# A change to a kernel

A Trainium2 kernel in raw Bass. Each change is traced through the code before it is run; then its result is given, and at the end why.

## The inputs

From the reference program:

~~~python
D_MODEL = 1024
BATCH = 1
SEQ = 512
DEPTH = 1
CHUNK = 64
Q_BLOCK = 128
EPS = 1e-6
H_A = 4
DH_A = 64
W_A = H_A * 2 * DH_A
H_B = 8
DH_B = 64
W_B = H_B * DH_B
H_I = 4
D_I = 64
TOPK_MAX = 256
N_MEM = 256
H_X = 4
DH_X = D_MODEL // H_X
N_GROUPS = 4
EXP_PER_GROUP = 8
N_EXPERTS = N_GROUPS * EXP_PER_GROUP
TOP_K_INNER = 2
D_EXPERT = 512
MOE_BLOCK = 256
IN_WIDTHS = (H_A * 2 * DH_A, H_A * 2 * DH_A, H_A * 2 * DH_A, H_B * DH_B, DH_B, DH_B, H_I * D_I, D_I, H_I)
D_IN = sum(IN_WIDTHS)
IN_SPLITS = tuple(sum(IN_WIDTHS[:i + 1]) for i in range(len(IN_WIDTHS) - 1))
kernel_name = "hybrid_diff_dsa_hiermoe_block"
_drawn_inputs = setup_inputs
def setup_inputs(seed: int = 0) -> dict:
    key = jax.random.key(seed)
    ks = jax.random.split(key, 32)
    def nrm(k, shape, scale):
        return jax.random.normal(k, shape, jnp.float32) * scale
    def gain(k, shape):
        return 1.0 + 0.02 * jax.random.normal(k, shape, jnp.float32)
    L, D = DEPTH, D_MODEL
    return {
        "x": nrm(ks[0], (BATCH, SEQ, D), 1.0),
        "mem": nrm(ks[1], (BATCH, N_MEM, D), 1.0),
        "mix_norm": gain(ks[2], (L, D)),
        "w_in": nrm(ks[3], (L, D, D_IN), D ** -0.5),
        "lam_q1": nrm(ks[4], (L, DH_A), 0.1),
        "lam_k1": nrm(ks[5], (L, DH_A), 0.1),
        "lam_q2": nrm(ks[6], (L, DH_A), 0.1),
        "lam_k2": nrm(ks[7], (L, DH_A), 0.1),
        "diff_subln": gain(ks[8], (L, 2 * DH_A)),
        "w_branch_a": nrm(ks[9], (L, W_A, D), W_A ** -0.5),
        "w_branch_b": nrm(ks[10], (L, W_B, D), W_B ** -0.5),
        "w_gate": nrm(ks[11], (L, D, 2 * D), D ** -0.5),
        "b_gate": nrm(ks[12], (L, 2 * D), 0.02),
        "w_out": nrm(ks[13], (L, D, D), D ** -0.5),
        "cross_norm": gain(ks[14], (L, D)),
        "mem_norm": gain(ks[15], (L, D)),
        "w_cq": nrm(ks[16], (L, D, D), D ** -0.5),
        "w_ckv": nrm(ks[17], (L, D, 2 * D), D ** -0.5),
        "w_co": nrm(ks[18], (L, D, D), D ** -0.5),
        "ffn_norm": gain(ks[19], (L, D)),
        "w_group": nrm(ks[20], (L, D, N_GROUPS), D ** -0.5),
        "b_group": nrm(ks[21], (L, N_GROUPS), 0.01),
        "w_router": nrm(ks[22], (L, D, N_EXPERTS), D ** -0.5),
        "b_router": nrm(ks[23], (L, N_EXPERTS), 0.01),
        "w1": nrm(ks[24], (L, N_EXPERTS, D, D_EXPERT), D ** -0.5),
        "w3": nrm(ks[25], (L, N_EXPERTS, D, D_EXPERT), D ** -0.5),
        "w2": nrm(ks[26], (L, N_EXPERTS, D_EXPERT, D), D_EXPERT ** -0.5),
        "final_norm": gain(ks[27], (D,)),
    }
def setup_inputs(seed=0):
    import zlib
    import numpy as np
    out = dict(_drawn_inputs(seed))
    spreads = {}
    factors = {'lam_q2': 2.759,
     'b_gate': 4.429,
     'cross_norm': 6.169,
     'mem_norm': 8.0,
     'b_group': 56.736,
     'b_router': 33.808,
     'final_norm': 9.706,
     'ffn_norm': 8.0}
    for name, (base, spread) in spreads.items():
        noise = np.random.default_rng([zlib.crc32(name.encode()), seed]).standard_normal(out[name].shape)
        drawn = base * np.exp(spread * noise) if base else spread * noise
        out[name] = __import__('jax').numpy.asarray(drawn.astype(out[name].dtype))
    for name, factor in factors.items():
        out[name] = (out[name] * factor).astype(out[name].dtype)
    return out
~~~

## The kernel

This version passes the check below. Parts that the changes do not touch are left out, as marked.

~~~python
import math
import concourse.bass as bass
from concourse import mybir
EPS = 1e-6
D = 1024
SEQ = 512
P = 128
KT = D // P
TT = SEQ // P
CHUNK = 64
H_A, DH_A = 4, 64
H_B, DH_B = 8, 64
H_I, D_I = 4, 64
K_SEL = min(256, SEQ // 4)
N_MEM = 256
MT = N_MEM // P
H_X = 4
DH_X = D // H_X
NG, EPG = 4, 8
NE = NG * EPG
DE = 512
BLK = 64
TOPK = 2
MAX_OVER = SEQ * TOPK // (BLK + 1) + 1
N_BLOCKS = -(-(NE + MAX_OVER + 1) // 2) * 2
NQ = N_BLOCKS // 2
NOQ = NQ - NE // 2
NONE_AT = 2048
LAMBDA_INIT = 0.8 - 0.6 * math.exp(-0.3 * 0)
BIG = 1e30
TAKEN = -3e38
NROUND = K_SEL // 8
C_QA, C_KA, C_VA = 0, 512, 1024
C_QB, C_KB, C_VB = 1536, 2048, 2112
C_QI, C_KI, C_WI = 2176, 2432, 2496
def build(nc, x, mem, mix_norm, w_in, lam_q1, lam_k1, lam_q2, lam_k2, diff_subln, w_branch_a, w_branch_b,
# ... lines 37 to 39 left out
    ACT, ALU, AX = mybir.ActivationFunctionType, mybir.AluOpType, mybir.AxisListType
    sbuf_at = [-(-nc.sbuf_base // 32) * 32]
    def region(nbytes):
        start = sbuf_at[0]
        sbuf_at[0] += -(-nbytes // 32) * 32
        return start
    def at(name, shape, dtype, start, offset=0):
        return nc.alloc_sbuf_tensor_at(name, shape, dtype, offset=start + offset)
    KB = 1024
    R_RAW = region(48 * KB)
    R_W = region(32 * KB)
    R_A = region(32 * KB)
    R_B = region(32 * KB)
    R_C = region(41 * KB)
    R_H = region(16 * KB)
    R_S = region(8 * KB - 1200)
    WORK1, DIST, ZERO = R_S, R_S + KB, R_S + 3 * KB
    small_at = [4 * KB]
    WCH = 2048
# ... lines 59 to 61 left out
    E_SLOTS = [R_A, R_RAW + 32 * KB, R_B, R_RAW, R_RAW + 16 * KB, R_W, R_W + 16 * KB, R_B + 16 * KB, R_A + 16 * KB]
    NS = len(E_SLOTS)
# ... lines 64 to 76 left out
    oT_lo = at("oT_lo", [P, KT, SEQ], f32r, R_B, 16 * KB)
    vbwi = at("vbwi", [DH_B + H_I, SEQ], f32, R_B)
    qaT = at("qaT", [P, H_A, SEQ], f32, R_C)
    kaT = at("kaT", [P, H_A, SEQ], f32, R_C, 8 * KB)
# ... lines 81 to 98 left out
    RT = 1988
# ... lines 100 to 108 left out
    XT = [at(f"XT{b}", [P, KT, P], f32, R_C, (24, 8)[b] * KB) for b in (0, 1)]
    sg = at("sg", [P, DE], f32, R_C, 20 * KB)
    Hs = at("Hs", [P, DE], f32, R_C, 22 * KB)
    HT = at("HT", [P, 4, P], f32, R_C, 28 * KB)
# ... lines 113 to 115 left out
    S = at("S", [P, SEQ], f32r, R_C, 39 * KB)
# ... lines 117 to 144 left out
    sbuf = [[at(f"s{a}{m}", [P, SEQ], f32, R_RAW, (32, 36, 24)[a] * KB + 2 * KB * m) for m in (0, 1)]
            for a in range(3)]
# ... lines 147 to 150 left out
    def small(name, shape, dtype=f32):
        n = 4
        for s in shape[1:]:
            n *= s
        t = at(name, shape, dtype, R_S, small_at[0])
        small_at[0] += -(-n // 32) * 32
        assert small_at[0] <= 8 * KB - 1200, small_at
        return t
# ... lines 159 to 197 left out
    def rview(*shape):
        n = 1
        for s in shape:
            n *= s
        v = rt[:, rt_at[0]:rt_at[0] + n]
        rt_at[0] += n
        assert rt_at[0] <= RT
        return v if len(shape) == 1 else v.rearrange("p (a b) -> p a b", b=shape[1])
    rview(64)
    r_iota, r_iotam = rview(NE), rview(NE)
# ... lines 208 to 217 left out
    xrows = nc.dram_tensor("xrows", (SEQ, D), f32).ap()
    ps = [nc.alloc_psum_tensor(f"ps{b}", [P, 512], f32) for b in range(8)]
# ... lines 220 to 228 left out
    def fm_chunk(src, c0):
        chunks.append((256, [(src[:, :, c0:c0 + 256], 0, KT, 0, 256)]))
        return len(chunks) - 1
    def tm_chunks(src, c0):
        for half in (0, 1):
            chunks.append((512, [(src[:, 4 * half:4 * half + 4, c0:c0 + 512], 0, 4, 0, 512)]))
        return len(chunks) - 2
    chunks.append((128, [(win[:, :, c:c + 64], 0, KT, o, 64) for o, c in ((0, C_KB), (64, C_KI))]))
    CH_K = 0
    chunks.append((68, [(win[:, :, C_VB:C_VB + 64], 0, KT, 0, 64), (win[:, :, C_WI:C_WI + 4], 0, KT, 64, 4)]))
    CH_VBWI = 1
    CH_QI = fm_chunk(win, C_QI)
    CH_QA = [fm_chunk(win, C_QA + 256 * j) for j in (0, 1)]
    CH_KA = [fm_chunk(win, C_KA + 256 * j) for j in (0, 1)]
    CH_VA = tm_chunks(win, C_VA)
    CH_QB = [fm_chunk(win, C_QB + 256 * j) for j in (0, 1)]
    CH_G = [fm_chunk(wg, 256 * j) for j in range(8)]
    CH_BR = []
    for j in range(4):
        chunks.append((256, [(wa[:, :, 256 * j:256 * j + 256], 0, 4, 0, 256),
                             (wb[:, :, 256 * j:256 * j + 256], 4, 8, 0, 256)]))
        CH_BR.append(len(chunks) - 1)
    CH_WO = [tm_chunks(wo, 512 * n) for n in (0, 1)]
    CH_CK = [fm_chunk(wckv, 256 * j) for j in range(4)]
    CH_CV = [tm_chunks(wckv, D + 512 * n) for n in (0, 1)]
    CH_CQ = [fm_chunk(wcq, 256 * j) for j in range(4)]
    CH_CO = [tm_chunks(wco, 512 * n) for n in (0, 1)]
    NCH = len(chunks)
    RING = 3
    raw_dmas = [0] * RING
    raw_need = []
    for n, (_, parts) in enumerate(chunks):
        raw_dmas[n % RING] += len(parts)
        raw_need.append(16 * raw_dmas[n % RING])
    def chunk_cols(n):
        ncol, parts = chunks[n]
        return ncol * max(k1 for _, _, k1, _, _ in parts)
    A_UNITS = [("A", qt, hd) for qt in range(TT) for hd in range(H_A)]
    B_UNITS = [("B", qt, pair) for qt in range(TT) for pair in range(H_B // 2)]
    UNITS = A_UNITS + B_UNITS
    steps = [("norm", "x"), ("cols",), ("split", 0)]
    steps += [("xT", k) for k in range(KT)] + [("split", 1)]
    def fm(n, js=(0, 1)):
        for j in js:
            steps.append(("fm", n, j))
        if n + 2 < NCH:
            steps.append(("split", n + 2))
    def tm(n, kind, between=()):
        steps.append(("tm", n, kind, 0))
        steps.append(("split", n + 2))
        steps.extend(between)
        steps.append(("tm", n, kind, 1))
        steps.extend([("tmout", n, kind)])
        if n + 3 < NCH:
            steps.append(("split", n + 3))
    fm(CH_K, (0,))
    steps.append(("vbwi",))
    steps.append(("split", CH_VBWI + 2))
    steps += [("fm", CH_QI, 0), ("vbwiT",), ("fm", CH_QI, 1), ("split", CH_QI + 2), ("lambda",)]
    selecting = [("index", qt, hd) for qt in range(1, TT) for hd in range(H_I)]
    selecting += [("topk", qt, r) for qt in range(1, TT) for r in range(NROUND)]
    def select(n=2):
        steps.extend(selecting[:n])
        del selecting[:n]
    for n in CH_QA + CH_KA:
        for j in (0, 1):
            steps.append(("fm", n, j))
            if j == 1:
                steps.append(("split", n + 2))
            select(4 if selecting[0][:2] != ("topk", 2) else 3)
    steps.append(("tm", CH_VA, "va", 0))
    select(5)
    steps += [("split", CH_VA + 2), ("score", 0), ("score", 1), ("tm", CH_VA, "va", 1)]
    select(5)
    steps += [("tmout", CH_VA, "va"), ("split", CH_VA + 3)]
    steps += [("exp", 0), ("exp", 1), ("score", 2)]
    for n in CH_QB:
        steps.append(("fm", n, 0))
        if n == CH_QB[1]:
            steps.append(("fin", 0))
        select(2)
        steps.append(("fm", n, 1))
        steps.append(("split", n + 2))
        select(2)
    gate_tiles = [(CH_G[g // 2], g % 2) for g in range(2 * KT)]
    for u in range(len(UNITS)):
        steps.append(("tr", u))
        if u + 1 < len(UNITS):
            steps.append(("fin", u + 1))
        if u + 3 < len(UNITS):
            _, qt, _ = UNITS[u + 3]
            assert not any(q <= qt for _, q, _ in selecting) or UNITS[u + 3][0] == "A"
            steps.append(("score", u + 3))
        if u + 2 < len(UNITS):
            steps.append(("exp", u + 2))
        if u % 4 == 0 and u:
            steps.append(("split", CH_G[u // 4 - 1] + 2))
        if u < 2 * len(gate_tiles):
            n, j = gate_tiles[u // 2]
            steps.append(("fm" if u % 2 else "fm_half", n, j))
        steps.append(("av", u))
        if u < 2 * TT or u >= len(A_UNITS):
            select(1)
        if u == len(UNITS) - 2:
            steps.append(("yanorm",))
    n = CH_BR[0]
    steps += [("sigmoid", 0), ("merge_b", n, 0)] + [("yT", "a", j) for j in range(4)] + [("merge_b", n, 1)]
    steps += [("split", CH_G[-1] + 2)] + [("sigmoid", i) for i in range(1, KT // 2)]
    for n in CH_BR:
        for j in (0, 1):
            steps += [("merge_b", n, j)] if n > CH_BR[0] else []
            steps += [("merge_a", n, j), ("merge", n, j)]
        steps.append(("split", n + 2))
    steps.append(("norm", "mem"))
    tm(CH_WO[0], "wo0")
    n = CH_WO[1]
    steps += [("tm", n, "wo1", 0), ("split", n + 2)] + [("mT", k) for k in range(KT // 2)]
    steps += [("tm", n, "wo1", 1), ("tmout", n, "wo1")] + [("mT", k) for k in range(KT // 2, KT)]
    steps.append(("split", n + 3))
    pieces = [("h1sum", t) for t in range(TT)] + [("h1root",)] + [("h1scale", t) for t in range(TT)]
    for n in CH_CK:
        for j in (0, 1):
            steps += [("fm", n, j)] + ([("split", n + 2)] if j else []) + [pieces.pop(0)]
    tm(CH_CV[0], "vc0", between=pieces)
    n = CH_CV[1]
    steps += [("tm", n, "vc1", 0), ("split", n + 2)] + [("cT", k) for k in range(KT // 2)]
    steps += [("tm", n, "vc1", 1), ("tmout", n, "vc1")] + [("cT", k) for k in range(KT // 2, KT)]
    steps.append(("split", n + 3))
    fm(CH_CQ[0])
    for hx in range(1, H_X):
        n = CH_CQ[hx]
        steps.append(("fm", n, 0))
        if hx == 1:
            steps.append(("cscore", 0))
        if hx >= 2:
            steps.append(("cav", hx - 2))
        steps += [("cfin", hx - 1), ("fm", n, 1), ("ctr", hx - 1), ("split", n + 2), ("cscore", hx)]
    steps += [("cav", H_X - 2), ("cfin", H_X - 1)]
    n = CH_CO[0]
    steps += [("tm", n, "co0", 0), ("ctr", H_X - 1), ("tm_last", n, "co0"), ("split", n + 2), ("cav", H_X - 1),
              ("tm", n, "co0", 1), ("tmout", n, "co0"), ("split", n + 3)]
    steps += [("tm", CH_CO[1], "co1", 0)]
    steps += [("co", 0), ("co", 1), ("fT", 0), ("hv", 0), ("hv", 1), ("hc", 0), ("hc", 1), ("hx", 0), ("co", 2), ("fT", 1),
              ("hv", 2), ("hx", 1), ("co", 3), ("hc", 2), ("logits", 0), ("fT", 2), ("hv", 3), ("fT", 3), ("hx", 2),
              ("logits", 1), ("hc", 3), ("hx", 3), ("logits", 2), ("logits", 3)]
    steps = [s for s in steps if s[0] != "split" or s[1] < NCH]
    steps += [("norm", "h2"), ("rank",), ("x_at",)]
    use, fills = {}, [0]
    def fill(*key):
        use[key] = (fills[0] % 8, fills[0] // 8)
        fills[0] += 1
    for s in steps:
        kind = s[0]
        if kind == "fm_half":
            fill("fm", *s[1:])
        elif s in use:
            continue
        elif kind in ("cols", "xT", "mT", "cT", "fm", "vbwi", "vbwiT", "index", "yT", "rank", "x_at", "av"):
            fill(*s)
        elif kind == "fT":
            for half in (0, 1):
                fill(*s, half)
        elif s == ("logits", 0):
            fill("logits")
        elif kind == "tm" and s[3] == 0:
            for t in range(MT if s[2][:2] == "vc" else TT):
                fill("tm", s[1], t)
        elif kind in ("score", "tr"):
            u = UNITS[s[1]]
            for m in range(1 if (kind, u[0]) == ("tr", "A") else 2):
                fill(kind, s[1], m)
        elif kind in ("merge_a", "merge_b"):
            fill("merge", *s[1:], "ab".index(kind[-1]))
        elif kind in ("cscore", "ctr", "cav"):
            for m in (0, 1):
                fill(*s, m)
    bank_uses = [max([n + 1 for b, n in use.values() if b == bank] or [0]) for bank in range(8)]
    sem = nc.alloc_semaphore
    bank_full = [sem(f"bank_full{b}") for b in range(8)]
# ... lines 408 to 440 left out
    NORMS, SUM_UPTO, OUT_UPTO, NORM_NO = {}, {}, {}, {}
# ... lines 442 to 448 left out
    T_NO = {}
    for s in steps:
        if s[0] in ("xT", "yT", "mT", "cT") or s[0] == "av" and UNITS[s[1]][0] == "B":
            T_NO[s] = len(T_NO) + 1
    def kv(qt):
        return P * (qt + 1)
    halves = [s[1] for s in steps if s[0] == "tm" and s[3] == 0]
    def used_when(n):
        if n in halves:
            return half_used, halves.index(n) + 1
        if n - 1 in halves:
            key = ("tm", n - 1, (MT if n - 1 in CH_CV else TT) - 1)
        elif n == CH_VBWI:
            key = ("vbwi",)
        elif n == CH_K:
            key = ("fm", n, 0)
        elif n in CH_BR:
            key = ("merge", n, 1, 0)
        else:
            key = ("fm", n, 1)
        return bank_full[use[key][0]], use[key][1] + 1
    MERGES = [s for s in steps if s[0] == "merge"]
    LAST_CAV = ("cav", H_X - 1, 1)
    NPAIR = NE // 2
    SEQ_W = []
# ... lines 474 to 477 left out
    W_AT = {ec: n for n, ec in enumerate(SEQ_W)}
    def both_used(p, c):
        return W_AT[2 * p + 1, c] + 1
    HALVED = [(0, 0), (0, 1), (0, 2), (1, 0), (1, 1), (NPAIR - 1, 1), (NPAIR - 1, 2)]
    LOADS, PLACE, LAST_OF = [], {}, {}
# ... lines 483 to 496 left out
    for e, c in SEQ_W:
        if e % 2 or c % 2:
            continue
        if (e // 2, c // 2) in HALVED:
# ... lines 501 to 505 left out
    COMB = [(t, n) for t in range(TT) for n in (0, 1)]
    NC = len(COMB)
    COMB_BANK = [(6, 3, 4, 5)[i % 4] for i in range(NC)]
    def comb_bank(p, j):
        return (6, 3, 7, 1)[j % 4] if p == NPAIR - 2 and j >= NC // 2 else COMB_BANK[j]
    LAST_COMB = [(0, 0), (1, 0), (0, 1), (1, 1), (2, 0), (2, 1), (3, 0), (3, 1)]
    U_BANK = [2, 0]
    OUT_ACT = 1
    LAST_BANK = [6, 3, 1, 2, 0, 7, 4, 5]
# ... lines 515 to 518 left out
    def expert_src(e, c, n):
        v = (w1v, w3v, w2v)[c // 2]
        if c >= 4 and isinstance(e, int) and e // 2 == NPAIR - 1:
            v = w2v_last
        rows = 4 if c < 4 else 2
        k = slice(rows * (c % 2), rows * (c % 2 + n))
        if isinstance(e, int):
            return v[e, :, k]
        return v[bass.ds(e, 1), :, k].rearrange("e p k n -> (e p) k n")
    def row_tile(kk):
        return slice(kk, D, 8)
    def hidden_tile(ff, p=0):
        return slice(P * ff, P * ff + P) if p == NPAIR - 1 else slice(ff, DE, 4)
    def place_view(slot, start, c, n):
        return eraw[slot][:, start:start + WCH * n].rearrange("p (k n) -> p k n", n=512 if c < 4 else D)
    block = nc.Block()
    with block:
        @block.sync
        def _(sp):
# ... lines 538 to 545 left out
            def load_chunk(n):
                if n >= RING:
                    sp.wait_ge(w_lo, n - RING + 1)
                ncol, parts = chunks[n]
                dst = raw[n % RING][:, 0:chunk_cols(n)].rearrange("p (k n) -> p k n", n=ncol)
                for src, k0, k1, c0, nc_ in parts:
                    sp.dma_start(dst[:, k0:k1, c0:c0 + nc_], src).then_inc(raw_loaded[n % RING], 16)
            def load_expert(n):
                slot, start, e, c, halves, _ = LOADS[n]
                sp.dma_start(place_view(slot, start, c, halves), expert_src(e, c, halves)).then_inc(e_loaded[slot], 16)
            def load_place(slot):
                for n in range(2 * slot, 2 * slot + 2):
                    assert LOADS[n][0] == slot
                    load_expert(n)
            for s in steps:
                if s == ("norm", "h2"):
# ... lines 562 to 569 left out
                    for n in (1, 2):
                        load_place(n)
                elif s[0] == "split":
                    if s[1] == 0:
                        for n in range(RING - 1):
# ... lines 575 to 577 left out
                elif s == ("cscore", H_X - 1):
                    b, n = use["fm", CH_CQ[-1], 1]
                    sp.wait_ge(bank_full[b], n + 1)
                    load_place(0)
# ... lines 582 to 590 left out
            load_place(NS - 1)
            for n in range(2 * NS, len(LOADS)):
                sp.wait_ge(e_wused, LOADS[n][-1])
                load_expert(n)
            sp.wait_ge(slots_done, 1)
            n_over = sp.value_load(over_i[0:1, 0:1], min_val=0, max_val=MAX_OVER)
            with sp.If(n_over > 0):
                with sp.Fori(NE, n_over + NE) as i:
                    e = sp.value_load(over_i[0:1, bass.ds(i - (NE - 1), 1)], min_val=0, max_val=NE - 1)
                    sp.wait_ge(e_wused, len(SEQ_W))
                    sp.wait_ge(over_pe, i * 5 - (NE * 5 - 1))
                    for c in range(6):
# ... lines 603 to 608 left out
        def _(pool):
            links = [0]
            def link(ins):
                links[0] += 1
                ins.then_inc(pool_chain, 1)
                pool.wait_ge(pool_chain, links[0])
# ... lines 615 to 626 left out
            for dst, pattern, base, up in ((pairs, [[2 * BLK, NQ]], 0, 0), (odd_e, [[0, NE // 2], [1, 2]], 0, 0), (p_col, [[0, 1]], 0, 1),
                                           (tile_col, [[0, TOPK], [P, TT]], -NONE_AT, 0),
                                           (blocks_o, [[1, 2], [2, NOQ]], 0, 0)):
                pool.iota(dst[:, :], pattern=pattern, base=base, channel_multiplier=up, allow_small_or_imprecise_dtypes=True)
            pool.wait_ge(mg_low, len(MERGES))
            pool.dma_start(mrow[:, :, :], mem[0].rearrange("(t p) n -> p t n", p=P)).then_inc(mem_loaded, 16)
            pool.dma_start(h[:, :, :], x[0].rearrange("(t p) n -> p t n", p=P)).then_inc(h_loaded, 16)
# ... lines 634 to 640 left out
            def take_pair(p):
                pool.memset(blk[:, :], 0.0).then_inc(cleared, 1)
                pool.wait_ge(cleared, p + 1)
                if p == 0:
                    pool.wait_ge(xf_stored, 16 * TT)
                    pool.wait_ge(x_found, 1)
                pool.indirect_dma_start(out=blk[:, :], out_offset=None, in_=xrows,
                                        in_offset=bass.IndirectOffsetOnAxis(ap=x_at[:, p:p + 1], axis=0),
                                        bounds_check=SEQ - 1, oob_is_err=False).then_inc(blk_loaded, 16)
# ... lines 650 to 672 left out
        def _(act):
            def tile_of(*key):
                b, n = use[key]
                act.wait_ge(bank_full[b], n + 1)
                return ps[b]
            def freed(*key):
                return bank_free[use[key][0]]
            def copied(*key):
                b, n = use[key]
                act.wait_ge(bank_free[b], n + 1)
            def root(name, c, step=0):
                act.wait_ge(n_mean, NORM_NO[name] + step)
                act.activation(sqr[:, c], vv[:, c], ACT.Sqrt).then_inc(n_root, 1)
            def norm(name):
# ... lines 687 to 693 left out
                for t in range(NORMS[name]):
# ... lines 695 to 698 left out
                    act.activation(junk_raw[:, :], src[:, t, :], ACT.Square, accum_out=ss[:, t:t + 1]).then_inc(n_sum, 1)
                    if name == "x" and t % 2:
                        root(name, slice(t - 1, t + 1), t // 2)
                if name != "x":
                    root(name, slice(0, NORMS[name]))
            def store_row(t):
                act.wait_ge(n_out, OUT_UPTO["h1"] + t + 1)
                act.dma_start(xrows[P * t:P * t + P, :], xf[:, t, :]).then_inc(xf_stored, 16)
            for t in range(TT):
                act.dma_start(xrow[:, t, :], x[0, P * t:P * t + P, :]).then_inc(x_loaded[t], 16)
            for s in steps:
# ... lines 710 to 743 left out
                elif kind == "h1root":
                    root("h1", slice(0, TT))
                elif kind == "split":
                    n = s[1]
                    act.wait_ge(raw_loaded[n % RING], raw_need[n])
# ... lines 749 to 764 left out
                elif kind == "fT":
                    t = s[1]
                    act.activation(fT[:, 0:4, P * t:P * t + P],
                                   tile_of(*s, 0)[:, :].rearrange("p (k n) -> p k n", n=P), ACT.Copy).then_inc(freed(*s, 0), 1)
                elif kind == "fm":
                    n, j = s[1:]
                    p = tile_of(*s)
                    if n == CH_K:
                        lower, upper = slice(0, 64), slice(64, P)
                        act.activation(kbT[lower, :], p[lower, :], ACT.Copy)
# ... lines 775 to 783 left out
                    elif n in CH_KA:
                        act.activation(kaT[:, 2 * CH_KA.index(n) + j, :], p[:, :], ACT.Copy).then_inc(freed(*s), 1)
                    elif n in CH_QB:
                        act.activation(qbT[:, 2 * CH_QB.index(n) + j, :], p[:, :], ACT.Copy,
                                       scale=DH_B ** -0.5).then_inc(freed(*s), 1)
                    elif n in CH_G:
# ... lines 790 to 794 left out
                    elif n in CH_CQ:
                        act.activation(qcT[:, 2 * CH_CQ.index(n) + j, :], p[:, :], ACT.Copy,
                                       scale=DH_X ** -0.5).then_inc(freed(*s), 1)
                elif kind == "vbwi":
                    act.activation(vbwi[:, :], tile_of(*s)[0:DH_B + H_I, :], ACT.Copy).then_inc(freed(*s), 1)
                elif kind == "vbwiT":
                    p = tile_of(*s)[:, 0:TT * 68].rearrange("p (t n) -> p t n", n=68)
                    act.activation(wi[:, :, :], p[:, :, 64:68], ACT.Copy, scale=H_I ** -0.5 * D_I ** -0.5)
                    act.activation(vb[:, :, :], p[:, :, 0:64], ACT.Copy).then_inc(freed(*s), 1)
                elif kind == "tmout" and s[2] in ("va", "vc0", "vc1"):
                    n, what = s[1:]
                    for t in range(MT if what != "va" else TT):
# ... lines 807 to 816 left out
                elif kind == "exp":
                    u = s[1]
                    _, qt, _ = UNITS[u]
                    for m in (0, 1):
                        act.wait_ge(max_done, 2 * u + m + 1)
                        b = sbuf[u % 3][m][:, 0:kv(qt)]
                        act.activation(b, b, ACT.Exp, bias=nmax[:, u % 3, m:m + 1],
                                       accum_out=ssum[:, u % 3, m:m + 1]).then_inc(exp_done, 1)
                elif kind == "fin" and UNITS[s[1]][0] == "B":
                    u = s[1]
                    qt = UNITS[u][1]
                    act.wait_ge(sum_inverted, u - len(A_UNITS) + 1)
                    for m in (0, 1):
                        b = sbuf[u % 3][m][:, 0:kv(qt)]
                        ins = act.activation(b, b, ACT.Copy, scale=rsum[:, u % 3, m:m + 1])
                    ins.then_inc(fin_done, 1)
                elif kind == "tr":
                    u = s[1]
                    br, qt, _ = UNITS[u]
                    for m in range(1 if br == "A" else 2):
                        p = tile_of("tr", u, m)
# ... lines 838 to 841 left out
                elif kind == "av":
                    u = s[1]
                    br, qt, j = UNITS[u]
                    if br == "A":
                        p = tile_of(*s)
# ... lines 847 to 854 left out
                elif kind == "sigmoid":
                    for g in (2 * s[1], KT + 2 * s[1]):
                        copied("fm", CH_G[g // 2], 1)
                        v = gates[:, g:g + 2, :].rearrange("p g n -> p (g n)")
                        act.activation(v, v, ACT.Sigmoid).then_inc(sig_done, 1)
# ... lines 860 to 889 left out
            def rows_kept(p):
                act.wait_ge(xt_done, p + 1)
                if p >= 2:
                    act.wait_ge(e_wused, both_used(p - 2, 3))
                act.wait_ge(gain_loaded, 16 * 6)
                for k in range(4):
                    ins = act.activation(XT[p % 2][:, k, :], ps[0][:, P * k:P * k + P], ACT.Copy, scale=gain_x[:, k:k + 1])
                ins.then_inc(xt_kept, 1)
            def hidden(p):
                act.wait_ge(turned, p + 1)
                if p:
                    act.wait_ge(e_wused, both_used(p - 1, 5))
                act.activation(HT[:, :, :], ps[3][:, :].rearrange("p (f n) -> p f n", n=P), ACT.Copy).then_inc(ht_kept, 1)
            def last_hidden(half):
                p = NPAIR - 1
                act.wait_ge(turned, p + half + 1)
                act.wait_ge(e_wused, both_used(p - 1, 5))
                act.activation(HT[:, 2 * half:2 * half + 2, :],
                               ps[U_BANK[half]][:, 0:2 * P].rearrange("p (f n) -> p f n", n=P),
                               ACT.Copy).then_inc(ht_kept, 1)
            def output(p):
                if p:
                    act.wait_ge(comb_made, NC * p)
                for n in (0, 1):
                    if n == 0:
                        act.wait_ge(y_half, p + 1)
                    else:
                        act.wait_ge(e_wused, both_used(p, 5))
                    act.activation(Yh[:, 512 * n:512 * n + 512], ps[4 + n][:, :], ACT.Copy).then_inc(yh_kept, 1)
# ... lines 919 to 966 left out
        def _(dve):
            links = [0]
            def link(ins):
                links[0] += 1
                ins.then_inc(dve_chain, 1)
                dve.wait_ge(dve_chain, links[0])
            def tile_of(*key):
                b, n = use[key]
                dve.wait_ge(bank_full[b], n + 1)
                return ps[b]
            def freed(*key):
                return bank_free[use[key][0]]
            def copied(*key):
                b, n = use[key]
                dve.wait_ge(bank_free[b], n + 1)
            def inverse_root(name, n, c, step=0):
                v, r, w = vv[:, c], rs[:, c], nw[:, c]
                if name != "x" and step == 0:
                    dve.wait_ge(n_out, OUT_UPTO[name] - NORMS[name])
                dve.tensor_scalar(v, ss[:, c], 1.0 / n, EPS, ALU.mult, ALU.add).then_inc(n_mean, 1)
                dve.wait_ge(n_root, NORM_NO[name] + step)
                link(dve.reciprocal(r, sqr[:, c]))
                link(dve.tensor_tensor(w, r, r, ALU.mult))
                link(dve.tensor_tensor(w, w, v, ALU.mult))
                link(dve.tensor_scalar(w, w, -0.5, 1.5, ALU.mult, ALU.add))
                link(dve.tensor_tensor(r, r, w, ALU.mult))
# ... lines 993 to 1005 left out
            def norm_of_tile(name, t):
                dve.wait_ge(n_sum, SUM_UPTO[name] - TT + t + 1)
                inverse_root(name, D, slice(t, t + 1), t)
                dve.scalar_tensor_tensor(h[:, t, :], h[:, t, :], rs[:, t:t + 1], gain_o[:, :],
                                         ALU.mult, ALU.mult).then_inc(n_out, 1)
            for s in steps:
                kind = s[0]
                if kind == "norm" and s[1] != "h2":
                    norm(s[1])
                elif kind == "lambda":
# ... lines 1016 to 1027 left out
                elif kind == "h1scale":
                    t = s[1]
                    dve.tensor_scalar(hn[:, t, :], h[:, t, :], rs[:, t:t + 1], None, ALU.mult).then_inc(n_out, 1)
                elif kind == "split":
                    n = s[1]
                    w = chunk_cols(n)
# ... lines 1034 to 1068 left out
                elif kind == "score":
                    u = s[1]
                    br, qt, j = UNITS[u]
                    for m in (0, 1):
                        if br == "A" or qt == 0:
                            d = dist[:, SEQ - kv(qt):SEQ]
                        else:
# ... lines 1076 to 1078 left out
                        b = sbuf[u % 3][m][:, 0:kv(qt)]
                        if u >= 3 and m == 0:
                            tile_of("tr", u - 3, 0 if UNITS[u - 3][0] == "A" else 1)
                        dve.scalar_tensor_tensor(b, d, -slope, p[:, 0:kv(qt)], ALU.mult, ALU.add).then_inc(freed("score", u, m), 1)
                        copied("score", u, m)
                        dve.tensor_reduce(nmax[:, u % 3, m:m + 1], b, AX.X, ALU.max, negate=True).then_inc(max_done, 1)
                elif kind == "fin":
                    u = s[1]
                    br, qt, _ = UNITS[u]
                    dve.wait_ge(exp_done, 2 * u + 2)
                    if u >= 3:
# ... lines 1090 to 1098 left out
                elif kind == "av":
                    u = s[1]
                    br, qt, j = UNITS[u]
                    if br == "B":
                        c = slice(P * qt, P * qt + P)
# ... lines 1104 to 1106 left out
                elif kind == "yanorm":
                    copied("av", len(A_UNITS) - 1)
                    inverse_root("ya", 2 * DH_A, slice(0, 16))
                    y = ya[:, :, :].rearrange("p t (j n) -> p (t j) n", n=P)
# ... lines 1111 to 1156 left out
                elif kind == "norm":
                    pass
                elif kind == "tmout" and s[2][:2] in ("wo", "co"):
                    n, what = s[1:]
                    half = int(what[2])
# ... lines 1162 to 1179 left out
                elif kind == "cav":
                    hx = s[1]
                    for m in (0, 1):
                        dve.wait_ge(act_hi, len(T_NO) + 2 * hx + m + 1)
                        dve.tensor_tensor(oT_lo[:, 2 * hx + m, :], tile_of("cav", hx, m)[:, :],
                                          oT_hi[:, 2 * hx + m, :].bitcast(f32), ALU.subtract).then_inc(freed("cav", hx, m), 1)
# ... lines 1186 to 1191 left out
            def first_max(values, width, best, onehot, tmp, least):
                wide = [P, TT, width]
                im = r_iotam[:, 0:width].unsqueeze(1).to_broadcast(wide)
                link(dve.tensor_reduce(best, values, AX.X, ALU.max))
                link(dve.tensor_tensor(tmp, values, best.unsqueeze(2).to_broadcast(wide), ALU.is_equal))
                link(dve.tensor_tensor(tmp, tmp, im, ALU.mult))
                link(dve.tensor_reduce(least, tmp, AX.X, ALU.min))
                link(dve.tensor_tensor(onehot, im, least.unsqueeze(2).to_broadcast(wide), ALU.is_equal))
# ... lines 1200 to 1211 left out
            def pair_hots(one_pair, values):
                for v, col in values:
                    if col is None:
                        ins = dve.tensor_scalar(v[:, :, :], one_pair[:, :, :], p_col[:, 0:1], None, ALU.mult)
                    else:
                        ins = dve.tensor_tensor(v[:, :, :], one_pair[:, :, :],
                                                col[:, :].unsqueeze(2).to_broadcast(one_pair.shape), ALU.mult)
                return ins
            def lane_hots(one_lane, lane, places):
                wide = [P, TOPK * TT, P]
                return dve.tensor_tensor(one_lane[:, :, :], lane[:, :].unsqueeze(1).to_broadcast(wide),
                                         places[:, :].unsqueeze(2).to_broadcast(wide), ALU.is_equal)
# ... lines 1224 to 1277 left out
            def rows_kept(p):
                dve.wait_ge(xt_done, p + 1)
                if p >= 2:
                    dve.wait_ge(e_wused, both_used(p - 2, 3))
                dve.tensor_tensor(XT[p % 2][:, 4:8, :], ps[7][:, :].rearrange("p (k n) -> p k n", n=P),
                                  gain_x[:, 4:8].unsqueeze(2).to_broadcast([P, 4, P]), ALU.mult).then_inc(xt_kept, 1)
            def owned(p):
                slots = pair_slots[:, p:p + 1]
                dve.tensor_scalar(S[:, :], slot_row[:, 0, :], slots, None, ALU.is_equal).then_inc(s_done, 1)
                dve.wait_ge(s_done, 2 * p + 1)
                dve.scalar_tensor_tensor(S[:, :], slot_row[:, 1, :], slots, S[:, :].bitcast(f32),
                                         ALU.is_equal, ALU.add).then_inc(s_done, 1)
            def rest(p):
                for n in (0, 1):
                    dve.wait_ge(yh_kept, 2 * p + n + 1)
                    c = slice(512 * n, 512 * n + 512)
                    dve.tensor_tensor(Yl[:, c], ps[4 + n][:, :], Yh[:, c].bitcast(f32), ALU.subtract).then_inc(yl_kept, 1)
            def add_one(no, t, n, bank):
                dve.wait_ge(comb_made, no + 1)
                if no >= NC:
                    dve.wait_ge(comb_added, no + 1 - NC // 2)
                v = h[:, t, 512 * n:512 * n + 512]
                dve.tensor_tensor(v, ps[bank][:, :], v, ALU.add).then_inc(comb_added, 1)
            def add_half(p, half):
                for j in range(NC // 2 * half, NC // 2 * (half + 1)):
                    add_one(NC * p + j, *COMB[j], comb_bank(p, j))
# ... lines 1304 to 1346 left out
                def far_link(ins):
                    far_links[0] += 1
                    ins.then_inc(over_chain, 1)
                    dve.wait_ge(over_chain, far_links[0])
# ... lines 1351 to 1402 left out
        def _(pe):
            def opened(*key):
                b, n = use[key]
                if n:
                    pe.wait_ge(bank_free[b], n)
                return ps[b]
            def full(*key):
                return bank_full[use[key][0]]
            def copied(*key):
                b, n = use[key]
                pe.wait_ge(bank_free[b], n + 1)
            def product(o, ahi, alo, bhi, blo, start, stop):
                pe.matmul(o, ahi, bhi, start=start, stop=False)
                pe.matmul(o, ahi, blo, start=False, stop=False)
                return pe.matmul(o, alo, bhi, start=False, stop=stop)
            def wview(n):
                ncol = chunks[n][0]
                return (w[n % 2][:, 0:chunk_cols(n)].rearrange("p (k n) -> p k n", n=ncol) for w in (whi, wlo))
            def pair_table(o, one_lane, lanes, values):
                for j in range(TOPK * TT):
                    for v in values:
                        ins = pe.matmul(o, one_lane[:, j, lanes], v[:, j, :], start=(j == 0 and v is values[0]),
                                        stop=(j == TOPK * TT - 1 and v is values[-1]))
                return ins
            IDLE_BANK = [b for b in range(8) if b not in [use[k][0] for k in (("logits",), ("rank",), ("x_at",))]][0]
            def stay_awake(n):
                for _ in range(n):
                    pe.matmul(ps[IDLE_BANK][:, 0:256], ident[:, :], gain_o[:, 0:256], start=True, stop=True)
            for s in steps:
                kind = s[0]
                if kind == "cols":
# ... lines 1434 to 1436 left out
                    for t in range(TT):
# ... lines 1438 to 1441 left out
                        for k in range(KT - 1):
                            ins = pe.transpose(opened("xT", k)[:, P * t:P * t + P], xrow[:, t, P * k:P * k + P], ident[:, :])
                            if t == TT - 1:
                                ins.then_inc(full("xT", k), 1)
                elif s[0] == "xT" and s[1] < KT - 1:
                    pass
                elif kind == "fT":
# ... lines 1449 to 1475 left out
                elif kind == "yT":
# ... lines 1477 to 1482 left out
                    ins.then_inc(full(*s), 1)
                elif kind in ("fm", "fm_half"):
                    n, j = s[1:]
                    halved = ("fm_half", n, j) in steps
# ... lines 1487 to 1495 left out
                    if halved:
                        ks = range(KT // 2) if kind == "fm_half" else range(KT // 2, KT)
                    o = (ps[use["fm", n, j][0]] if halved and kind == "fm" else opened("fm", n, j))[:, 0:ncol]
                    ahi, alo = wview(n)
                    c = slice(P * j, P * j + P)
                    for k in ks:
                        if j == 0 and n in (CH_K, CH_CK[0], CH_CQ[0]):
                            copied(src, k)
                        ins = product(o, ahi[:, k, c], alo[:, k, c], bhi[:, k, :], blo[:, k, :], k == 0, k == KT - 1)
                    if kind == "fm":
                        ins.then_inc(full(*s), 1)
                elif kind == "vbwi":
                    pe.wait_ge(w_lo, CH_VBWI + 1)
                    o = opened(*s)
                    ahi, alo = wview(CH_VBWI)
                    for k in range(KT):
                        ins = product(o[0:DH_B + H_I, :], ahi[:, k, :], alo[:, k, :], xT_hi[:, k, :], xT_lo[:, k, :],
                                      k == 0, k == KT - 1)
                    ins.then_inc(full(*s), 1)
                elif kind == "vbwiT":
                    copied("vbwi")
                    o = opened(*s)
                    for t in range(TT):
                        ins = pe.transpose(o[:, 68 * t:68 * t + 68], vbwi[:, P * t:P * t + P],
                                           ident[0:DH_B + H_I, 0:DH_B + H_I])
                    ins.then_inc(full(*s), 1)
                elif kind == "tm":
# ... lines 1523 to 1537 left out
                    for ts, ks in passes:
                        if what == "co0" and half and ks[0] == 2:
                            for m in (0, 1):
                                copied("cav", H_X - 1, m)
                        for t in ts:
                            o = opened("tm", n, t) if half == 0 else ps[use[("tm", n, t)][0]]
                            a = slice(P * t, P * t + P)
                            for k in ks:
                                kk = 4 * half + k
                                ins = product(o[:, :], ahi[:, kk, a], alo[:, kk, a], bhi[:, k, :], blo[:, k, :],
                                              kk == 0, kk == KT - 1)
                            if half == 1 and ks[-1] == 3:
                                ins.then_inc(full("tm", n, t), 1)
                    if half == 0 and what != "co0":
                        ins.then_inc(half_used, 1)
                elif kind == "tm_last":
# ... lines 1554 to 1561 left out
                elif kind == "index":
                    qt, hd = s[1:]
                    if (qt, hd) == (1, 0):
                        pe.wait_ge(keys_copied, 32)
                        for j in (0, 1):
                            copied("fm", CH_QI, j)
                        copied("vbwiT")
                    a = slice(64 * (hd % 2), 64 * (hd % 2) + 64)
                    pe.matmul(opened(*s)[:, 0:kv(qt)], qiT[a, hd // 2, P * qt:P * qt + P], kiT[a, 0:kv(qt)],
                              start=True, stop=True).then_inc(full(*s), 1)
                elif kind == "score":
                    u = s[1]
                    br, qt, j = UNITS[u]
                    if (qt, j) == (0, 0):
                        for n in CH_QA + CH_KA if br == "A" else CH_QB:
                            for jj in (0, 1):
                                copied("fm", n, jj)
                    for m in (0, 1):
                        a = slice(64 * m, 64 * m + 64)
# ... lines 1581 to 1583 left out
                elif kind == "tr":
                    u = s[1]
                    br, qt, _ = UNITS[u]
                    pe.wait_ge(fin_done, u + 1)
                    for m in range(1 if br == "A" else 2):
# ... lines 1589 to 1592 left out
                elif kind == "av":
                    u = s[1]
                    br, qt, j = UNITS[u]
                    if u == 0:
                        for t in range(TT):
# ... lines 1598 to 1610 left out
                elif kind in ("merge_a", "merge_b"):
                    _, n, j = s
                    m = "ab".index(kind[-1])
                    if m and j == 0:
                        pe.wait_ge(w_lo, n + 1)
                    if n == CH_BR[0] and j == 0:
                        if m:
                            copied("av", len(UNITS) - 1)
                        else:
                            for jj in range(4):
# ... lines 1621 to 1629 left out
                elif kind == "cscore":
                    hx = s[1]
                    for n in (CH_CK if hx == 0 else []) + [CH_CQ[hx]]:
                        for j in (0, 1):
                            copied("fm", n, j)
                    for m in (0, 1):
                        o = opened("cscore", hx, m)
# ... lines 1637 to 1692 left out
            def transpose_rows(p):
                pe.wait_ge(blk_loaded, 16 * (p + 1))
                if p:
                    pe.wait_ge(xt_kept, 2 * p)
                for k in range(KT):
                    ins = pe.transpose(ps[7 * (k // 4)][:, P * (k % 4):P * (k % 4) + P], blk[:, row_tile(k)], ident[:, :])
                ins.then_inc(xt_done, 1)
            def up(p, c, ks=range(4)):
                at_ = [PLACE[2 * p + m, c] for m in (0, 1)]
                for slot, _, upto in at_:
                    pe.wait_ge(e_loaded[slot], upto)
                for k in ks:
                    kk = 4 * (c % 2) + k
                    for m, (slot, first, _) in enumerate(at_):
                        rows = slice(BLK * m, BLK * m + BLK)
                        ins = pe.matmul(ps[1 + c // 2][rows, :], XT[p % 2][:, kk, rows], eraw[slot][:, first + 512 * k:first + 512 * k + 512],
                                        start=(kk == 0), stop=(kk == KT - 1))
                        if k == 3:
                            ins.then_inc(e_wused, 1)
            def last_up(c):
# ... lines 1713 to 1716 left out
                for half in (0, 1):
                    h0 = DE // 2 * half
                    for k in range(4):
                        kk = 4 * (c % 2) + k
                        for m, (slot, first, _) in enumerate(at_):
                            rows = slice(BLK * m, BLK * m + BLK)
                            ins = pe.matmul(ps[U_BANK[half]][rows, 0:DE // 2], XT[p % 2][:, kk, rows],
                                            eraw[slot][:, first + 512 * k + h0:first + 512 * k + h0 + DE // 2],
                                            start=(kk == 0), stop=(kk == KT - 1))
                            if k == 3 and half:
                                ins.then_inc(e_wused, 1)
                            elif kk == KT - 1 and m:
                                ins.then_inc(u_half, 1)
            def turn_last(half):
                p = NPAIR - 1
                pe.wait_ge(h_done, p + half + 1)
                for ff in (2 * half, 2 * half + 1):
                    ins = pe.transpose(ps[U_BANK[half]][:, P * (ff % 2):P * (ff % 2) + P], Hs[:, hidden_tile(ff, p)], ident[:, :])
                ins.then_inc(turned, 1)
            def turn_hidden(p):
                pe.wait_ge(h_done, p + 1)
                if 0 < p < NPAIR - 1:
                    pe.wait_ge(comb_added, NC * p)
                for ff in range(4):
                    ins = pe.transpose(ps[3][:, P * ff:P * ff + P], Hs[:, hidden_tile(ff)], ident[:, :])
                ins.then_inc(turned, 1)
            def down(p, c):
# ... lines 1744 to 1746 left out
                pe.wait_ge(ht_kept, p + 2 if (p, c) == (NPAIR - 1, 5) else p + 1)
                if c == 4 and p:
                    pe.wait_ge(comb_added, NC * p if p < NPAIR - 1 else NC * p - NC // 2)
                for n, f in [(0, 0), (1, 0), (0, 1), (1, 1)] if c == 4 else [(0, 0), (0, 1), (1, 0), (1, 1)]:
# ... lines 1751 to 1760 left out
            def combine(t, n, bank):
                o = ps[bank][:, :]
                c = slice(512 * n, 512 * n + 512)
                pe.matmul(o, S[:, P * t:P * t + P], Yh[:, c], start=True, stop=False)
                pe.matmul(o, S[:, P * t:P * t + P], Yl[:, c], start=False, stop=True).then_inc(comb_made, 1)
            def combine_half(p, half):
                pe.wait_ge(s_done, 2 * p + 2)
                pe.wait_ge(yl_kept, 2 * p + 2)
                for j in range(NC // 2 * half, NC // 2 * (half + 1)):
                    if half and comb_bank(p, j) == COMB_BANK[j]:
                        pe.wait_ge(comb_added, NC * p + j - NC // 2 + 1)
                    combine(*COMB[j], comb_bank(p, j))
# ... lines 1773 to 1812 left out
            for b in range(8):
                if bank_uses[b] and b != use["x_at",][0]:
                    pe.wait_ge(bank_free[b], bank_uses[b])
            pe.wait_ge(x_found, 1)
# ... lines 1817 to 1869 left out
_INS = ["x", "mem", "mix_norm", "w_in", "lam_q1", "lam_k1", "lam_q2", "lam_k2", "diff_subln", "w_branch_a",
        "w_branch_b", "w_gate", "b_gate", "w_out", "cross_norm", "mem_norm", "w_cq", "w_ckv", "w_co", "ffn_norm",
        "w_group", "b_group", "w_router", "b_router", "w1", "w3", "w2", "final_norm"]
def kernel(**inputs):
# ... lines 1874 to 1878 left out
    for name in _INS:
        a = np.ascontiguousarray(inputs[name])
        arrays[f"in_{name}"] = a
        args[name] = nc.dram_tensor(f"in_{name}", a.shape, mybir.dt.from_np(a.dtype), kind="ExternalInput").ap()
    out = nc.dram_tensor("out", (1, SEQ, D), mybir.dt.float32, kind="ExternalOutput").ap()
# ... lines 1884 to 1886 left out
~~~

## The check

Each version is built for the chip and then run in the instruction-level simulator with its race detector on. The run must end, and the outputs must be finite and agree with the reference within bounds. A version can fail by a data race, a semaphore race, a deadlock, NaN or inf, wrong values, a read of memory that it has not written, or a refusal by the build. The simulator fills memory that was never written with NaN and refuses most reads of bytes that still belong to an earlier tile.

## Change 1, to the kernel above

~~~diff
--- before.py
+++ after.py
@@ -281,9 +281,7 @@
         steps.extend([("tmout", n, kind)])
         if n + 3 < NCH:
             steps.append(("split", n + 3))
-    fm(CH_K, (0,))
-    steps.append(("vbwi",))
-    steps.append(("split", CH_VBWI + 2))
+    steps += [("split", CH_K + 2), ("fm", CH_K, 0), ("vbwi",), ("split", CH_VBWI + 2)]
     steps += [("fm", CH_QI, 0), ("vbwiT",), ("fm", CH_QI, 1), ("split", CH_QI + 2), ("lambda",)]
     selecting = [("index", qt, hd) for qt in range(1, TT) for hd in range(H_I)]
     selecting += [("topk", qt, r) for qt in range(1, TT) for r in range(NROUND)]
@@ -308,12 +306,14 @@
             steps.append(("fin", 0))
         select(2)
         steps.append(("fm", n, 1))
+        if n == CH_QB[1]:
+            steps.append(("fin", 1))
         steps.append(("split", n + 2))
         select(2)
     gate_tiles = [(CH_G[g // 2], g % 2) for g in range(2 * KT)]
     for u in range(len(UNITS)):
         steps.append(("tr", u))
-        if u + 1 < len(UNITS):
+        if 0 < u < len(UNITS) - 1:
             steps.append(("fin", u + 1))
         if u + 3 < len(UNITS):
             _, qt, _ = UNITS[u + 3]
@@ -327,7 +327,7 @@
             n, j = gate_tiles[u // 2]
             steps.append(("fm" if u % 2 else "fm_half", n, j))
         steps.append(("av", u))
-        if u < 2 * TT or u >= len(A_UNITS):
+        if u % 4 and (u < 3 * TT or u >= len(A_UNITS)):
             select(1)
         if u == len(UNITS) - 2:
             steps.append(("yanorm",))
~~~

### Trace

1. Hunks in order.
   - Hunk A: ("split", 2) moves from behind ("fm", 0, 0) to in front of it; it touches whi/wlo[0], raw[2] and w_lo.
   - Hunk B adds ("fin", 1) behind ("fm", CH_QB[1], 1).
   - Hunk C drops the ("fin", 1) that unit 0 emitted. B and C touch sbuf[1], ssum/rsum column 1 and fin_done.
   - Hunk D thins select(1) in the unit loop, which moves topk rounds on the list.

2. Hunk A, step set. The old `fm(CH_K, (0,))` gave ("fm",0,0) and then ("split",2). The new list has the same items with the split first, so splits still run 0, 1, 2, 3. No step is lost or doubled. fill() ignores splits, so banks stay: cols 0, xT0..6 in 1..7, xT7 in 0, fm(0,0) in 1 (use 1), vbwi in 2 (use 1).

3. Can split 2 overwrite whi[0] while fm(0,0) still reads chunk 0? The guard is `used_when(n)`. For CH_K it returns the bank_full of ("fm", 0, 0), that is bank_full[1] >= 2, which is raised by the last matmul. The wait is keyed on the chunk and not on list position. Its call inside split sits in omitted lines; the helper serves exactly that purpose, and nothing in it depends on the step moving.

4. Does that wait now close a cycle? ScalarE and VectorE would stand in split 2 until PE finishes fm(0,0). PE needs the xT copies (`copied(src, k)`), the weights of split 0, and `opened`: bank_free[1] >= 1, from the xT0 copy. All of these precede split 2 on both engines. PE has no printed split branch, so it reaches fm(0,0) on its own. The evacuation of fm(0,0) comes later on ScalarE, and PE's next item, vbwi, needs w_lo >= 2 (split 1) and bank 2 free (xT1 copied). The first need for the K copies is ("index",1,0), through keys_copied >= 32, which comes well after. No cycle forms.

5. Loads: chunk 2 has n < RING, so `load_chunk` has no w_lo wait. Chunk 3 needs w_lo >= 1 and chunk 4 needs w_lo >= 2, both met before split 2 ends. The split order on SP is unchanged and raw_need is cumulative by chunk. The waits are satisfiable.

6. Hunks B and C, count of fin. fin 0 precedes ("fm",CH_QB[1],0)'s select and fin 1 follows ("fm",CH_QB[1],1). The loop then gives fin 2 at u=1, a middle one fin 16 at u=15, and fin 31 at u=30; u=31 gives none. Order is 0..31, each once, so `pe.wait_ge(fin_done, u + 1)` keeps its meaning: tr 0 may see 2, which passes >= 1, and tr 1 needs 2.

7. Are the data for the early fin 1 ready? VectorE waits exp_done >= 2*1+2 = 4. exp 0 and exp 1 are listed before score 2 and the QB chunks, and they need max_done up to 4 from scores 0 and 1, listed earlier still. Lambda is computed far earlier. The `u >= 3` branch does not apply to u=1.

8. Does fin 1 damage something that tr 0 still reads? Unit 0 uses sbuf[0] at 32 KB and unit 1 uses sbuf[1] at 36 KB; each pair takes 4 KB, so they are disjoint. score 2 fills sbuf[2] at 24–28 KB. The raw ring is three slots of 2048 floats, 0–24 KB if packed; its placement lines are omitted. rsum and ssum are indexed u % 3. score 4, which reuses sbuf[1], still waits for tr 1's bank_full through `tile_of("tr", u - 3, ...)`. Different columns and buffers separate them.

9. Hunk D by hand. K_SEL = 128, so NROUND = 16 and selecting has 12 + 48 = 60 items. QA/KA: seven selects of 4 = 28, then the head is ("topk",2,0), so 3 → 31. VA: 5+5 → 41. QB: 8 → 49. Remaining are ("topk",3,5..15), 11 items. Old: u=0..7 takes 8, u=16..18 takes 3. New: u=1,2,3,5,6,7,9,10,11 takes 9, u=17,18 takes 2. Both finish at u=18.

10. Does any branch B score use an unfinished selection? The first qt=3 B unit is 28, emitted at u=25, after u=18. For units 16..27 qt <= 2, and only q=3 items remain, so the assert holds. Rounds stay in order on VectorE, and `link` counts at emission. The topk body is omitted; its operands already live until u=18 in the old order.

11. Could a longer VectorE stretch at u=9..11 lock something? A topk step there waits on nothing later, since all index items were consumed in the first three selects. It only delays the next fin.

12. Weighing: the riskiest access is split 2's write of whi[0] ahead of fm(0,0) in the list, closed by `used_when` returning bank_full for ("fm", n, 0). The early fin 1 is closed by `dve.wait_ge(exp_done, 2 * u + 2)`. All three changes are reorderings with intact counts; the forecast is a pass, with a small doubt for the omitted split, fin and topk bodies.

Verdict before the run: it passes the check (chance of passing: 92 in 100).

### Result

The version passed the check. It also gave the right result on a Trainium2 chip.

## Why change 1 passed

A near version read memory that it had not written, or went out of bounds:

~~~text
RuntimeError: Attempt to read data for sbuf tensor rsum_181 (id: 138) accessed memory that's uninitialized
~~~

From that version to this one:

~~~diff
--- before.py
+++ after.py
@@ -307,4 +307,6 @@
         select(2)
         steps.append(("fm", n, 1))
+        if n == CH_QB[1]:
+            steps.append(("fin", 1))
         steps.append(("split", n + 2))
         select(2)
~~~

The place easiest to break is the hand-over of unit 1's `fin`. The loop guard is now `if 0 < u < len(UNITS) - 1`, so unit 0 no longer emits ("fin", 1), and the loop yields only fin 2 to fin 31. What keeps the schedule whole is `if n == CH_QB[1]: steps.append(("fin", 1))`. With fin 0, every unit again has one fin, in order, and VectorE's fin 1 still waits `exp_done, 2 * u + 2`, which is 4.

The near version lacks just those two lines. Nothing then normalises unit 1. PE's `pe.wait_ge(fin_done, u + 1)` only counts, so fin 2 could stand in for fin 1. The message says `rsum_181` was read uninitialized. The deciding rule is from the code: rsum is indexed `u % 3`, and column 1 would first be written by fin 4, too late for unit 1. Likely the reader is unit 1's own later work in branch A, whose body is left out; the message does not name the instruction.

The moved split is guarded by `used_when`, which for `CH_K` returns the bank_full count of ("fm", 0, 0), whatever the list position. The thinned `select` still empties `selecting` at u=18, before the first qt=3 branch B score at u=25.

The trace in hindsight. The forecast was right. Step 6 decided it: fins 0 to 31, each once and in order; step 7 showed fin 1's data ready. Recounted: 60 selection items, 49 taken before the unit loop, 11 left, finished at u=18 in both orders; fm(0,0) is use 1 of bank 1. Step 3 rested on the left-out split body, step 8 on the left-out raw ring placement, step 10 on the left-out topk body. The pass settles those doubts for this schedule in the simulator, and the chip run gave the right result. The trace did not say what would happen if fin 1 were missing: a count on fin_done does not identify which unit was finished.

To carry over. When a software-pipelined step is moved out of a loop into its prologue, list the step's indices across both places and confirm each occurs exactly once and in order, because a counting semaphore can be satisfied by the next unit's step.
